# A change to a kernel

A Trainium2 kernel in raw Bass. Each change is traced through the code before it is run; then its result is given, and at the end why.

## The inputs

From the reference program:

~~~python
D_MODEL = 1024
BATCH = 1
SEQ = 1024
DEPTH = 1
DEC_BATCH = 8
DEC_SEQ = 4
PAST_LEN = 4096
PAGE_SIZE = 128
D_CONV = D_MODEL // 2
CONV_WIDTH = 3
N_HEADS = 8
HEAD_DIM = 64
D_ATTN = N_HEADS * HEAD_DIM
Q_BLOCK = 128
FORGET_BIAS_INIT = 3.0
N_MEM = 256
N_XHEADS = 4
XHEAD_DIM = 128
D_XATTN = N_XHEADS * XHEAD_DIM
N_GROUPS = 4
EXPERTS_PER_GROUP = 8
N_EXPERTS = N_GROUPS * EXPERTS_PER_GROUP
TOP_K = 2
D_EXPERT = D_MODEL // 2
ROW_BLOCK = 128
D_IN = 3 * D_CONV + 3 * D_ATTN + N_HEADS + 2 * D_MODEL
RMS_EPS = 1e-6
kernel_name = 'hybrid_conv_fox_hmoe_step'
~~~

The reference program's inputs, by name, type and shape:

~~~text
x_prompt: float32 [1, 1024, 1024]
x_sample: float32 [8, 4, 1024]
cache_k: float32 [1, 320, 128, 8, 64]
cache_v: float32 [1, 320, 128, 8, 64]
cache_logf: float32 [1, 320, 128, 8]
cache_mem_k: float32 [1, 8, 256, 4, 128]
cache_mem_v: float32 [1, 8, 256, 4, 128]
state_conv: float32 [1, 8, 2, 512]
page_table: int32 [8, 32]
mem_prompt: float32 [1, 256, 1024]
norm_mix: float32 [1, 1024]
w_in: float32 [1, 1024, 5128]
b_forget: float32 [1, 8]
conv_w: float32 [1, 3, 512]
conv_b: float32 [1, 512]
w_up_conv: float32 [1, 512, 1024]
w_up_attn: float32 [1, 512, 1024]
w_mix_out: float32 [1, 1024, 1024]
norm_xattn: float32 [1, 1024]
norm_mem: float32 [1, 1024]
w_xq: float32 [1, 1024, 512]
w_xk: float32 [1, 1024, 512]
w_xv: float32 [1, 1024, 512]
w_xo: float32 [1, 512, 1024]
norm_ffn: float32 [1, 1024]
w_router_group: float32 [1, 1024, 4]
w_router_expert: float32 [1, 4, 1024, 8]
w_expert_gate: float32 [1, 32, 1024, 512]
w_expert_up: float32 [1, 32, 1024, 512]
w_expert_down: float32 [1, 32, 512, 1024]
norm_final: float32 [1024]
~~~

## The kernel

This version passes the check below. Parts that the changes do not touch are left out, as marked.

~~~python
from contextlib import ExitStack
import numpy as np
# ... lines 3 to 8 stand in the diff
ALU = mybir.AluOpType
ACT = mybir.ActivationFunctionType
AX = mybir.AxisListType.X
ds = bass.ds
P = 128
D = 1024
KD = D // P
SEQ = 1024
DB, DS = 8, 4
NS = DB * DS
NT = SEQ + NS
PT = SEQ // P
TILES = PT + 1
DC = D // 2
KC = DC // P
H, HD = 8, 64
DA = H * HD
QH = DS * H
PAST, PAGE = 4096, 128
PAGES = PAST // PAGE
# ... lines 29 to 50 left out
C_ID, C_CAUSAL, C_BEFORE, C_PAGES, C_MASK = 0, P, 2 * P, 3 * P, 4 * P
C_DIAG = C_MASK + DB * NS
C_SELQ = C_DIAG + DA
# ... lines 54 to 57 left out
CW = C_TOK + TILES
def constants():
    c = np.zeros((P, CW), np.float32)
    r = np.arange(P)
    c[:, C_ID:C_ID + P] = np.eye(P)
    c[:, C_CAUSAL:C_CAUSAL + P] = np.where(r[None, :] <= r[:, None], 0.0, NEG)
    c[:, C_BEFORE:C_BEFORE + P] = r[:, None] < r[None, :]
    g, j = r // PAGES, r % PAGES
    c[:, C_PAGES:C_PAGES + P] = (g[:, None] == g[None, :]) & (j[:, None] > j[None, :])
# ... lines 67 to 79 stand in the diff
        self.order, self.index, self.count = [], {}, {"act": 0, "dve": 0}
# ... lines 81 to 84 left out
    def bank(self, *tag):
        return self.index[tag] % 8
# ... lines 87 to 96 left out
def build_program(nc, t):
    ctx = ExitStack()
    with ctx:
        top = [16512]
        def area(nbytes):
            at = top[0]
            top[0] += -(-nbytes // 32) * 32
            assert top[0] <= 229344, top[0]
            return at
        def at(name, shape, offset, dt=F32):
            return nc.alloc_sbuf_tensor_at(name, shape, dt, offset=offset).ap()
        def new(name, shape, dt=F32):
            n = 4 if dt != BF16 else 2
            for s in shape[1:]:
                n *= s
            return at(name, shape, area(n), dt)
        def sem(name):
            return ctx.enter_context(nc.semaphore(name))
        consts = new("consts", [P, CW])
# ... lines 116 to 128 stand in the diff
        blke = new("blke", [1, MAXB + 1], I32)
        nblk = new("nblk", [1, 1], I32)
        rowi = new("rowi", [P, 1], I32)
# ... lines 132 to 134 left out
        qs = new("qs", [P, KC, NS])
        ks = new("ks", [P, KC, NS])
        a_norm = area(KD * NT * 4)
        xnT = at("xnT", [P, KD, NT], a_norm)
        a_ring = area(2 * KD * 512 * 4)
        ring = [at(f"ring{s}", [P, KD, 512], a_ring + s * KD * 512 * 4) for s in range(2)]
        a_v = area(TILES * DA * 4)
        a_u = area(KC * UW * 4)
        a_o = area(KC * NT * 4)
        vtok = at("vtok", [P, TILES, DA], a_v)
# ... lines 145 to 148 left out
        a_qk = area(2 * KC * NT * 4)
# ... lines 150 to 166 left out
        def bank(n):
            return ps[n // 2][:, (n % 2) * 512:(n % 2) * 512 + 512]
# ... lines 169 to 172 left out
        pair = at("pair", [P, PT, P], w + 8 * 4096)
        fstat = at("fstat", [P, 4, 4], w + 9 * 4096)
        past = at("past", [P, 2, PAGE * H], a_qk)
# ... lines 176 to 195 stand in the diff
        xr = [at(f"xr{p}", [P, D], w2 + 8448 + p * 4096) for p in range(2)]
        a_x = a_v + TILES * D * 4
        assert a_x + 15600 <= a_qk
# ... lines 199 to 217 left out
        cnt = at("cnt", [P, 4, NE], w + 8 * 4096 + 1120)
# ... lines 219 to 224 stand in the diff
        wd = at("wd", [P, DE // P, D], a_qk)
        xg = at("xg", [P, D], w)
# ... lines 227 to 230 left out
        yb = at("yb", [P, D], w + 8192 + 6144)
        yy = [[at(f"yy{k}{p}", [P, D], a_norm + (2 * k + p) * 4096) for p in range(2)] for k in range(2)]
# ... lines 233 to 239 stand in the diff
        mem_in, halo_in, wfz_in = sem("mem_in"), sem("halo_in"), sem("wfz_in")
# ... lines 241 to 247 left out
        past_in, pgi_in, totals_ready, after_ready, rev_stored = (
            sem(n) for n in ("past_in", "pgi_in", "totals_ready", "after_ready", "rev_stored"))
# ... lines 250 to 254 left out
        fo_full, fo_read = sem("fo_full"), sem("fo_read")
# ... lines 256 to 267 stand in the diff
        ck_in = [sem(f"ck_in{p}") for p in range(2)]
# ... lines 269 to 340 left out
        class Norm:
# ... lines 342 to 348 left out
            def act_stats(self, act, src, wait_src):
                for i in range(self.n):
# ... lines 351 to 354 left out
                    nc.scalar.activation(junk[0:r, :], src(i)[0:r, :], ACT.Square,
                                         accum_out=self.stat[0:r, i:i + 1]).then_inc(self.squared, 1)
# ... lines 357 to 399 left out
        def groups(u):
            i, first = u % PT, (u // PT) * 12 + (u % PT if u % PT < 4 else 2 * (u % PT) - 4)
# ... lines 402 to 404 left out
        LOADS = {"cc": (w3(t["w_in"], O_CC), None), "cx": (w3(t["w_in"], O_CX), None),
# ... lines 406 to 412 left out
        def ring_load(sp, name):
            n = RING_ORDER.index(name)
            src, after = LOADS[name]
# ... lines 416 to 425 left out
        def apart(eng):
            eng.sem_inc(passed, 1)
        block = ctx.enter_context(nc.Block())
        @block.sync
        def _(sp):
            sp.dma_start(consts, t["consts"]).then_inc(consts_in, 16)
# ... lines 432 to 435 left out
            sp.dma_start(gain, t["norm_mix"].to_broadcast([P, D])).then_inc(gain_in, 16)
# ... lines 437 to 445 left out
            sp.dma_start(gain, t["norm_mem"].to_broadcast([P, D])).then_inc(gain_in, 16)
# ... lines 447 to 451 left out
            for p in range(2):
                sp.dma_start(negk[p], neg_d[p:p + 1, 0:SEQ].to_broadcast([P, SEQ])).then_inc(negk_in[p], 16)
            with sp.Fori(1, H // 2) as hp:
                for p in range(2):
                    sp.wait_ge(fs_max, hp * 16 - 8 + 8 * p)
# ... lines 457 to 471 stand in the diff
                        sp.dma_start(kpage[g % 2][:, p, :], t["cache_k"][ds(page, 1)].rearrange("a s d -> (a s) d")
                                     ).then_inc(k_in[g % 2], 16)
            sp.wait_ge(so_full, DB)
            for name in ("ga0", "gb0"):
# ... lines 476 to 481 stand in the diff
            sp.dma_start(gain, t["norm_xattn"].to_broadcast([P, D])).then_inc(gain_in, 16)
# ... lines 483 to 495 left out
            sp.dma_start(gain, t["norm_ffn"].to_broadcast([P, D])).then_inc(gain_in, 16)
# ... lines 497 to 500 left out
            sp.dma_start(gain, t["norm_final"].to_broadcast([P, D])).then_inc(gain_in, 16)
# ... lines 502 to 533 left out
        def _(pe):
# ... lines 535 to 600 left out
            with pe.Fori(0, H // 2) as hp:
                def scores(u, p, i):
# ... lines 603 to 640 left out
                weigh(2 * PT - 1, PT - 1)
                pe.wait_ge(fo_read, hp * 16 + 16)
                for i in range(PT):
# ... lines 644 to 715 stand in the diff
                for k in range(KC):
# ... lines 717 to 760 left out
            for b in range(DB):
# ... lines 762 to 765 left out
                if b % 2:
                    R.pe_free(pe, "ss", b // 2)
                    rows = slice(b // 2 * 32, b // 2 * 32 + 32)
# ... lines 769 to 872 left out
        def _(act):
# ... lines 874 to 881 left out
            for f, n in FN:
                if n < COLS - 1:
                    copy(("cc", f, n), uT[:, f, HALO + n * NC_:HALO + (n + 1) * NC_], lambda b: b[:, 0:NC_])
                else:
# ... lines 886 to 892 stand in the diff
                copy(("k", f, n), kT[:, f, cols_of(n)], lambda b: b[:, 0:NC_])
            act.drain()
            nc.scalar.activation(qs, qT[:, :, SEQ:NT], ACT.Copy)
# ... lines 896 to 899 left out
            nc.scalar.activation(lf[:, 1, :], lf[:, 1, :], ACT.Ln, bias=1.0).then_inc(ln_ready, 1)
# ... lines 901 to 917 left out
            with act.Fori(0, H // 2) as hp:
                def exp(u):
                    act.wait_ge(fs_max, hp * 16 + u + 1)
                    n = (u % PT + 1) * P
                    nc.scalar.activation(prob[u % 2][:, 0:n], prob[u % 2][:, 0:n], ACT.Exp, bias=fstat[:, 1, u % 4:u % 4 + 1],
                                         accum_out=fstat[:, 2, u % 4:u % 4 + 1]).then_inc(fs_exp, 1)
                for p in range(2):
                    nc.scalar.activation(qz[p][p * HD:(p + 1) * HD, :],
                                         qT.rearrange("p c n -> p (c n)")[p * HD:(p + 1) * HD, ds(hp * NT, SEQ)],
                                         ACT.Copy).then_inc(qz_ready, 1)
                exp(0)
                for u, p, i in units():
                    for g, j0, nj in groups(u):
                        if g % 2 == 0:
# ... lines 932 to 934 left out
                            nc.scalar.activation(probT[u % 2][:, j0:j0 + nj, :], bank(4)[:, 0:nj * P].rearrange(
                                "p (j x) -> p j x", j=nj), ACT.Copy).then_inc(ft_act, 1)
                    if u + 1 < 2 * PT:
                        exp(u + 1)
# ... lines 939 to 963 stand in the diff
# ... lines 964 to 972 left out
            XSCALE = XD ** -0.5
            def cross_exp(i):
                act.wait_ge(x_max, i + 1)
                for half in range(2):
                    for h in (2 * half, 2 * half + 1):
                        last = nc.scalar.activation(xp[i % 2][:, h, :], bank(R.bank("xs", i, half))[
                            :, (h % 2) * NMEM:(h % 2 + 1) * NMEM], ACT.Exp, bias=xstat[:, i % 2, 4 + h:5 + h],
                            scale=XSCALE, accum_out=xstat[:, i % 2, 8 + h:9 + h])
                    last.then_inc(R.by["act"], 1)
                act.drain()
                act.sem_inc(x_exp, 1)
# ... lines 984 to 1022 left out
            def copy_results():
                nc.scalar.activation(yb, ps[3][:, :], ACT.Copy).then_inc(d_read, 1)
            act.sem_inc(d_read, 1)
# ... lines 1026 to 1048 left out
        def _(dve):
# ... lines 1050 to 1052 left out
            dve.sem_inc(made_up, 1)
            n_mix.dve_scale(dve, lambda i: resid[:, i, :], 1)
# ... lines 1055 to 1062 stand in the diff
            dve.drain()
            dve.sem_inc(totals_ready, 1)
            nc.vector.memset(after[:, :, :, PAGE - 1:PAGE], 0.0)
            for g in range(2):
                for h in range(H):
                    gates = past[:, g, :].rearrange("p (s h) -> p h s", h=H)[:, h, :]
                    nc.vector.tensor_tensor_scan(after[:, g, h, 0:PAGE - 1][:, ::-1],
                                                 ones[:, 0:1].to_broadcast([P, PAGE - 1]), gates[:, 1:PAGE][:, ::-1],
                                                 0.0, ALU.mult, ALU.add)
            dve.drain()
# ... lines 1073 to 1081 stand in the diff
                last = nc.vector.tensor_copy(samples(uT[:, c, :])[:, :, 0:HALO], bank(R.bank("halo"))[
                    :, c * 2 * DB:(c + 1) * 2 * DB].rearrange("p (b s) -> p b s", b=DB))
            last.then_inc(R.by["dve"], 1)
            for f, n in FN:
# ... lines 1086 to 1088 left out
                if n < COLS - 1:
                    u = uT[:, f, HALO + n * NC_:HALO + (n + 1) * NC_]
                    nc.vector.tensor_tensor(u, b[:, 0:NC_], u, ALU.mult).then_inc(R.by["dve"], 1)
                else:
# ... lines 1093 to 1095 left out
                    nc.vector.tensor_tensor(u, b[:, NC_ - NS:NC_].rearrange("p (b s) -> p b s", b=DB), u,
                                            ALU.mult).then_inc(R.by["dve"], 1)
# ... lines 1098 to 1148 left out
            with dve.Fori(0, H // 2) as hp:
                def biased(u, p, i):
# ... lines 1151 to 1157 left out
                    nc.vector.tensor_tensor_reduce(out=prob[u % 2][:, 0:n], in0=ps[u % 2][:, 0:n], in1=negk[p][:, 0:n],
                                                   scale=1.0, scalar=-3e38, op0=ALU.add, op1=ALU.max,
                                                   accum_out=fstat[:, 0, u % 4:u % 4 + 1])
# ... lines 1161 to 1163 left out
                def divide(u, p, i):
# ... lines 1165 to 1169 left out
                    nc.vector.tensor_scalar(pair[:, i, p * HD:(p + 1) * HD], bank(6 + u % 2)[:, p * HD:(p + 1) * HD],
                                            fstat[:, 3, u % 4:u % 4 + 1], None, ALU.mult).then_inc(fo_read, 1)
                biased(*units()[0])
                for u, p, i in units():
# ... lines 1174 to 1182 left out
                    if u:
# ... lines 1184 to 1248 stand in the diff
                    R.made(dve, y, f, n)
                    nc.vector.tensor_tensor(gate[m][x % 2], bank(R.bank(y, f, n))[:, 0:NC_], gate[m][x % 2], ALU.mult
# ... lines 1251 to 1299 left out
            for b in range(DB):
# ... lines 1301 to 1303 left out
                if b % 2:
                    R.made(dve, "ss", b // 2)
                    rows = slice(b // 2 * 32, b // 2 * 32 + 32)
                    nc.vector.tensor_copy(sp_[rows, :], bank(R.bank("ss", b // 2))[rows, 0:NMEM]).then_inc(R.by["dve"], 1)
# ... lines 1308 to 1310 left out
            nc.vector.tensor_scalar(sxstat[:, 1:2], sxstat[:, 0:1], -(XD ** -0.5), None, ALU.mult).then_inc(sx_max, 1)
# ... lines 1312 to 1314 left out
            nc.vector.tensor_scalar(sp_, sp_, sxstat[:, 3:4], None, ALU.mult).then_inc(sx_norm, 1)
# ... lines 1316 to 1322 left out
            def ffn_free(i):
                R.made(dve, "nffn", i, 1)
# ... lines 1325 to 1330 stand in the diff
            nc.vector.memset(empty[:, :, 0:1], 0)
            nc.vector.memset(empty[:, :, 1:2], 2 * NT)
            dve.drain()
            dve.sem_inc(empty_ready, 1)
# ... lines 1335 to 1337 left out
            nc.vector.tensor_copy(lg[0:NS, PT, :], b[0:NS, PT * 36:TILES * 36]).then_inc(R.by["dve"], 1)
# ... lines 1339 to 1348 left out
            TT(t4[1], gl, over(0, NG), ALU.subtract).then_inc(g_sub, 1)
# ... lines 1350 to 1432 left out
            TT(hh, bank(1), sg, ALU.mult).then_inc(h_ready, 1)
            with dve.Fori(1, n) as b:
# ... lines 1435 to 1440 left out
                TT(hh, bank(1), sg, ALU.mult).then_inc(h_ready, 1)
# ... lines 1442 to 1452 left out
        def _(pool):
# ... lines 1454 to 1458 left out
            pool.wait_ge(pgi_in, 16)
# ... lines 1460 to 1469 stand in the diff
            R.read(pool, "v", TILES - 1)
            store(t["v_prompt"].rearrange("(i p) d -> p i d", p=P), vtok[:, 0:PT, :])
# ... lines 1472 to 1485 left out
            store(t["mv_prompt"].rearrange("(i p) d -> p i d", p=P), memV)
# ... lines 1487 to 1498 stand in the diff
            pool.wait_ge(empty_ready, 1)
# ... lines 1500 to 1514 left out
            with nc.allow_non_contiguous_dma("one number of a row for each partition"):
# ... lines 1516 to 1531 left out
                with pool.Fori(1, n) as b:
# ... lines 1533 to 1543 left out
                    pool.sem_inc(y_free, 1)
# ... lines 1545 to 1563 left out
_OUTS = [("y_prompt", (SEQ, D), (1, SEQ, D)), ("y_sample", (NS, D), (DB, DS, D)),
# ... lines 1565 to 1567 left out
         ("conv_sample", (DB * 2, DC), (1, DB, 2, DC)), ("k_sample", (NS, DA), (1, DB, DS, H, HD)),
# ... lines 1569 to 1575 stand in the diff
    out["cache_logf"] = a["cache_logf"].reshape(-1, PAGE * H)
# ... lines 1577 to 1606 left out
~~~

## The check

Each version is built for the chip and then run in the instruction-level simulator with its race detector on. The run must end, and the outputs must be finite and agree with the reference within bounds. A version can fail by a data race, a semaphore race, a deadlock, NaN or inf, wrong values, a read of memory that it has not written, or a refusal by the build. The simulator fills memory that was never written with NaN and refuses most reads of bytes that still belong to an earlier tile.

## Change 1, to the kernel above

~~~diff
--- before.py
+++ after.py
@@ -3,6 +3,7 @@
 import concourse.bass as bass
 from concourse import mybir
 F32 = mybir.dt.float32
+F32R = mybir.dt.float32r
 BF16 = mybir.dt.bfloat16
 I32 = mybir.dt.int32
 U32 = mybir.dt.uint32
@@ -67,13 +68,19 @@
     qh, s = np.arange(DS * H), np.arange(NS)
     own = (s[None, None, :] // DS == np.arange(DB)[None, :, None]) & (s[None, None, :] % DS <= (qh // H)[:, None, None])
     c[:QH, C_MASK:C_MASK + DB * NS] = np.where(own, 0.0, NEG).reshape(QH, -1)
-    c[:QH, C_DIAG:C_DIAG + DA] = (qh % H)[:, None] == (np.arange(DA) // HD)[None, :]
-    c[:QH, C_SELQ:C_SELQ + DS] = (qh // H)[:, None] == np.arange(DS)[None, :]
+    for part in range(2):
+        rows = slice(part * QH, (part + 1) * QH)
+        c[rows, C_DIAG:C_DIAG + DA] = (qh % H)[:, None] == (np.arange(DA) // HD)[None, :]
+        c[rows, C_SELQ:C_SELQ + DS] = (qh // H)[:, None] == np.arange(DS)[None, :]
     c[:, C_GRP:C_GRP + NE] = np.arange(NE) // EG
     c[:, C_EXP:C_EXP + NE] = np.arange(NE)
     c[:, C_BLK:C_BLK + MAXB] = np.arange(MAXB)
     c[:, C_TOK:C_TOK + TILES] = r[:, None] + P * np.arange(TILES)[None, :]
     return c
+def rev_selectors():
+    r, qh = np.arange(P), np.arange(QH)
+    sel = [(r[:, None] % 8 == g) & (r[:, None] // 8 % H == qh[None, :] % H) for g in range(8)]
+    return np.stack(sel, 1).reshape(P, 8 * QH).astype(np.float32)
 class Results:
     def __init__(self, full, by_act, by_dve):
         self.full, self.by = full, {"act": by_act, "dve": by_dve}
@@ -116,13 +123,12 @@
         ident = consts[:, C_ID:C_ID + P]
         identb = new("identb", [P, P], BF16)
         causalb = new("causalb", [P, P], BF16)
-        gain = new("gain", [P, D])
+        a_gain = area(D * 4)
+        gain = at("gain", [P, D], a_gain)
         ss = new("ss", [P, 6, TILES])
         convp = new("convp", [P, 4 * KC + 1])
         ones = new("ones", [P, 1])
         pages = new("pages", [1, DB * PAGES], I32)
-        beforeb = new("beforeb", [P, P], BF16)
-        onesb = new("onesb", [P, P], BF16)
         wgt = new("wgt", [P, 2, TILES])
         dest = new("dest", [P, 2, TILES], I32)
         pairs = new("pairs", [P, 2, TILES, 2], I32)
@@ -176,20 +182,29 @@
         after = at("after", [P, 2, H, PAGE], a_qk + 8192)
         ptot = at("ptot", [P, 2, H], a_qk + 16384)
         pgi = at("pgi", [P, 2], a_qk + 16384 + 64, I32)
-        kpage = [at(f"kpage{s}", [P, 4, DA], a_qk + s * 8192) for s in range(2)]
-        kpT = [at(f"kpT{s}", [P, KC, 512], a_qk + 16384 + s * 8192) for s in range(2)]
+        after_hi = at("after_hi", [P, 2, H, PAGE], a_qk)
+        kpT_hi = [at(f"kpT_hi{s}", [P, KC, 512], a_qk + s * 8192, F32R) for s in range(2)]
+        kpT_lo = [at(f"kpT_lo{s}", [P, KC, 512], a_qk + 16384 + s * 8192, F32R) for s in range(2)]
         vpage = [at(f"vpage{s}", [P, 4, DA], a_ring + s * 8192) for s in range(4)]
-        rev = at("rev", [QH, PAST], a_v)
+        v_lo = [at(f"v_lo{s}", [P, 4, DA], a_ring + s * 8192, F32R) for s in range(4)]
+        kpage = [at(f"kpage{s}", [P, 4, DA], a_v + s * 8192) for s in range(2)]
+        rev_f = gain[:, 0:512]
+        rev = at("rev", [P, 512], a_gain + 2048, F32R)
         sprob = at("sprob", [QH, PAST + NS], w)
         w2 = w + (PAST + NS) * 4
-        sprobT = at("sprobT", [P, PAGES, QH], w2)
-        snewT = at("snewT", [NS, QH], w2 + 4096)
-        own = at("own", [QH, DA], w2 + 4224)
-        qb = at("qb", [P, KC * (QH + 2)], w2 + 6272)
-        nbias = at("nbias", [QH, DB, NS], w2 + 6848)
-        nd = at("nd", [QH, NS], w2 + 7872)
-        nb = at("nb", [QH, NS], w2 + 8128)
-        sstat = at("sstat", [QH, 24], w2 + 8000)
+        sprobT = at("sprobT", [P, PAGES, 2 * QH], w2, F32R)
+        snewT_f = at("snewT", [NS, 2 * QH], w2 + 8192)
+        snewT = snewT_f.bitcast(F32R)
+        own = at("own", [2 * QH, DA], w2 + 8448)
+        qb = at("qb", [P, KC * (2 * QH + 2)], w2 + 10496, F32R)
+        qb_f = qb.bitcast(F32)
+        nbias = at("nbias", [QH, DB, NS], w2 + 11552)
+        nd = at("nd", [QH, NS], w2 + 12576)
+        nb = at("nb", [QH, 2, NS], w2 + 12704)
+        sstat = at("sstat", [QH, 24], w2 + 12960)
+        srecip = at("srecip", [2 * QH, 1], w2 + 13056)
+        v_hi = [at(f"v_hi{s}", [P, 2, DA], w2 + 13088 + s * 4096, F32R) for s in range(2)]
+        revsel = at("revsel", [P, 8 * QH], a_qk + 32768, F32R)
         upc = at("upc", [P, KC, D], a_v)
         upa = at("upa", [P, KC, D], w)
         gate = [[at(f"gate{m}{p}", [P, NC_], w2 + (2 * m + p) * NC_ * 4) for p in range(2)] for m in range(2)]
@@ -219,6 +234,8 @@
         cnti = at("cnti", [P, NE], w + 8 * 4096 + 1632, I32)
         hot = at("hot", [P, TILES, NE], w + 8 * 4096 + 1760, BF16)
         empty = at("empty", [P, MAXB + 3, 2], w + 8 * 4096 + 2336, I32)
+        beforeb = at("beforeb", [P, P], w + 8 * 4096 + 2784, BF16)
+        onesb = at("onesb", [P, P], w + 8 * 4096 + 3040, BF16)
         bcmp = at("bcmp", [1, MAXB, NE], w)
         bsum = at("bsum", [1, MAXB], w + MAXB * NE * 4)
         wg, wu = ring
@@ -233,7 +250,7 @@
         x3_d = nc.dram_tensor("x3_d", (NT, D), F32, kind="Internal").ap()
         row_d = nc.dram_tensor("row_d", ((MAXB + 3) * BLK, 2), I32, kind="Internal").ap()
         y_d = nc.dram_tensor("y_d", (2 * NT + 1, D), F32, kind="Internal").ap()
-        rev_d = nc.dram_tensor("rev_d", (DB, H, PAST), F32, kind="Internal").ap()
+        rev_d = nc.dram_tensor("rev_d", (DB, 2, H, PAST), F32, kind="Internal").ap()
         neg_d = nc.dram_tensor("neg_d", (H, NT), F32, kind="Internal").ap()
         consts_in, gain_in, gain_used = sem("consts_in"), sem("gain_in"), sem("gain_used")
         x_in = [sem(f"x_in{i}") for i in range(TILES)]
@@ -256,12 +273,14 @@
         fp_full, fp_read = sem("fp_full"), sem("fp_read")
         k_in = [sem(f"k_in{s}") for s in range(2)]
         v_in = [sem(f"v_in{s}") for s in range(4)]
-        rev_in, nd_in, nbias_ready, qb_ready = sem("rev_in"), sem("nd_in"), sem("nbias_ready"), sem("qb_ready")
+        rev_in, revsel_in, nd_in, qb_ready = sem("rev_in"), sem("revsel_in"), sem("nd_in"), sem("qb_ready")
         v_used = sem("v_used")
-        kt_full, kt_act, kt_dve = sem("kt_full"), sem("kt_act"), sem("kt_dve")
-        sc_full, sc_read = sem("sc_full"), sem("sc_read")
+        v_rounded, v_split = sem("v_rounded"), sem("v_split")
+        kt_full = sem("kt_full")
+        kt_hi, kt_lo = sem("kt_hi"), sem("kt_lo")
+        sc_full, sc_low, sc_read = sem("sc_full"), sem("sc_low"), sem("sc_read")
         s_max, s_exp = sem("s_max"), sem("s_exp")
-        t2_full, t2_act, t2_dve = sem("t2_full"), sem("t2_act"), sem("t2_dve")
+        t2_full, t2_hi, t2_lo = sem("t2_full"), sem("t2_hi"), sem("t2_lo")
         so_full, so_read, sx_full, sx_read = sem("so_full"), sem("so_read"), sem("sx_full"), sem("sx_read")
         upc_in, upa_in, mixed = sem("upc_in"), sem("upa_in"), sem("mixed")
         xr_in = [sem(f"xr_in{p}") for p in range(2)]
@@ -457,15 +476,16 @@
                     sp.dma_start(negk[p], neg_d[ds(hp * 2 + p, 1), 0:SEQ].to_broadcast([P, SEQ])
                                  ).then_inc(negk_in[p], 16)
             sp.wait_ge(fp_full, 1 + H // 2)
-            sp.wait_ge(rev_stored, 16 * DB)
+            sp.wait_ge(rev_stored, 16 * 2 * DB)
             for q in range(DS):
                 sp.dma_start(nd[q * H:(q + 1) * H, :], neg_d[:, SEQ:NT]).then_inc(nd_in, 16)
+            sp.dma_start(gain[:, 0:8 * QH], t["revsel"]).then_inc(revsel_in, 16)
             with sp.Fori(0, DB) as b:
-                sp.wait_ge(s_max, b + 1)
-                for q in range(DS):
-                    sp.dma_start(rev[q * H:(q + 1) * H, :], rev_d[ds(b, 1)].rearrange("a h s -> (a h) s")
-                                 ).then_inc(rev_in, 16)
                 for g in range(PAGES // 4):
+                    if g == 2:
+                        sp.wait_ge(s_max, b + 1)
+                        sp.dma_start(rev_f, rev_d[ds(b, 1)].rearrange("a x h (g s) -> (a x h g) s", g=8)
+                                     ).then_inc(rev_in, 16)
                     sp.wait_ge(kt_full, b * 32 + g * 4 + 4)
                     for p in range(4):
                         page = sp.value_load(pages[0:1, ds(b * PAGES + (g * 4 + p), 1)], min_val=0, max_val=N_POOL - 1)
@@ -476,6 +496,7 @@
                 ring_load(sp, name)
             sp.dma_start(upc, t["w_up_conv"].rearrange("(k p) n -> p k n", p=P)).then_inc(upc_in, 16)
             sp.dma_start(upa, t["w_up_attn"].rearrange("(k p) n -> p k n", p=P)).then_inc(upa_in, 16)
+            sp.wait_ge(sx_read, DB + 2)
             for i in range(2):
                 sp.dma_start(xr[i], t["x"][i * P:(i + 1) * P, :]).then_inc(xr_in[i], 16)
             sp.wait_ge(gain_used, 2)
@@ -644,72 +665,99 @@
                     last = nc.tensor.transpose(ps[0][:, i * P:(i + 1) * P], pair[:, i, :], ident)
                 last.then_inc(fp_full, 1)
             pe.wait_ge(fp_read, H // 2)
-            pe.sem_inc(kt_full, 8), pe.sem_inc(v_used, 4)
-            with pe.Fori(0, DB) as b:
-                def turn_keys(g):
-                    pe.wait_ge(k_in[g % 2], b * 256 + 64 * (g // 2 + 1))
-                    for c in range(KC):
-                        if g:
-                            pe.wait_ge(kt_dve if c % 2 else kt_act, b * 16 + 2 * (g - 1) + c // 2 + 1)
-                        for p in range(4):
-                            last = nc.tensor.transpose(bank(c)[:, p * PAGE:(p + 1) * PAGE],
-                                                       kpage[g % 2][:, p, c * P:(c + 1) * P], ident)
-                        last.then_inc(kt_full, 1)
-                def sample_scores(g):
-                    pe.wait_ge(kt_act, b * 16 + 2 * g + 2)
-                    pe.wait_ge(kt_dve, b * 16 + 2 * g + 2)
-                    if g >= 2:
-                        pe.wait_ge(sc_read, b * 9 + g - 1)
-                    for c in range(KC):
-                        last = nc.tensor.matmul(bank(4 + g % 2)[0:QH, :], qb[:, c * QH:(c + 1) * QH], kpT[g % 2][:, c, :],
-                                                start=c == 0, stop=c == KC - 1)
-                    last.then_inc(sc_full, 1)
-                def turn_sample_probs(r):
+            pe.sem_inc(kt_full, 8), pe.sem_inc(v_used, 8)
+            def turn_keys(b, g):
+                pe.wait_ge(k_in[g % 2], b * 256 + 64 * (g // 2 + 1))
+                for c in range(KC):
+                    if not (isinstance(b, int) and b + g == 0):
+                        pe.wait_ge(kt_lo, b * 32 + 4 * (g - 1) + c + 1)
+                    for p in range(4):
+                        last = nc.tensor.transpose(bank(c)[:, p * PAGE:(p + 1) * PAGE],
+                                                   kpage[g % 2][:, p, c * P:(c + 1) * P], ident)
+                    last.then_inc(kt_full, 1)
+            def sample_scores(b, g):
+                pe.wait_ge(kt_lo, b * 32 + 4 * g + 4)
+                if g >= 2:
+                    pe.wait_ge(sc_read, b * 9 + g - 1)
+                out = bank(4 + g % 2)[0:2 * QH, :]
+                for c in range(KC):
+                    for keys in (kpT_hi, kpT_lo):
+                        last = nc.tensor.matmul(out, qb[:, c * 2 * QH:(c + 1) * 2 * QH], keys[g % 2][:, c, :],
+                                                start=c == 0 and keys is kpT_hi, stop=c == KC - 1 and keys is kpT_lo)
+                    if c == 0:
+                        nc.tensor.matmul(out[0:QH, :], revsel[:, g * QH:(g + 1) * QH], rev, start=False, stop=False)
+                last.then_inc(sc_full, 1)
+            def new_scores(b):
+                pe.wait_ge(sx_read, b + 1)
+                for c in range(KC):
+                    last = nc.tensor.matmul(bank(6)[0:2 * QH, 0:NS], qb_f[:, c * 2 * QH:(c + 1) * 2 * QH], ks[:, c, :],
+                                            start=c == 0, stop=c == KC - 1)
+                last.then_inc(sc_full, 1)
+            def turn_sample_probs(b):
+                for r in range(4):
                     pe.wait_ge(s_exp, b * 5 + r + 1)
                     if r >= 2:
-                        pe.wait_ge(t2_dve if r % 2 else t2_act, b * (3 if r % 2 else 2) + 1)
+                        pe.wait_ge(t2_lo, b * 5 + r - 1)
                     apart(pe)
                     for j in range(8):
                         last = nc.tensor.transpose(bank(4 + r % 2)[:, j * QH:(j + 1) * QH],
                                                    sprob[:, (r * 8 + j) * PAGE:(r * 8 + j + 1) * PAGE], ident[0:QH, 0:QH])
                     last.then_inc(t2_full, 1)
-                def weigh_pages(r):
-                    pe.wait_ge(t2_dve if r % 2 else t2_act, b * (3 if r % 2 else 2) + r // 2 + 1)
-                    for g in (2 * r, 2 * r + 1):
-                        pe.wait_ge(v_in[g % 4], b * 128 + 64 * (g // 4 + 1))
-                        for p in range(4):
-                            j = g * 4 + p
-                            last = nc.tensor.matmul(bank(7)[0:QH, :], sprobT[:, j, :], vpage[g % 4][:, p, :],
-                                                    start=j == 0, stop=False)
-                        last.then_inc(v_used, 1)
-                pe.wait_ge(qb_ready, b + 1)
-                turn_keys(0)
-                for g in range(8):
-                    if g < 7:
-                        turn_keys(g + 1)
-                    sample_scores(g)
-                pe.wait_ge(sx_read, b + 1)
-                for c in range(KC):
-                    last = nc.tensor.matmul(bank(6)[0:QH, 0:NS], qb[:, c * QH:(c + 1) * QH], ks[:, c, :],
-                                            start=c == 0, stop=c == KC - 1)
-                last.then_inc(sc_full, 1)
-                turn_sample_probs(0), turn_sample_probs(1), weigh_pages(0)
-                turn_sample_probs(2), weigh_pages(1), turn_sample_probs(3), weigh_pages(2)
                 pe.wait_ge(s_exp, b * 5 + 5)
                 apart(pe)
                 nc.tensor.transpose(bank(6)[0:NS, 64:64 + QH], sprob[:, PAST:PAST + NS], ident[0:QH, 0:QH]
                                     ).then_inc(t2_full, 1)
-                weigh_pages(3)
-                pe.wait_ge(t2_dve, b * 3 + 3)
-                apart(pe)
-                nc.tensor.matmul(bank(7)[0:QH, :], snewT, vtok[0:NS, PT, :], start=False, stop=True).then_inc(so_full, 1)
+            def weigh_pages(b, g):
+                first = g == 0
+                for half in range(2):
+                    pe.wait_ge(v_split, b * 16 + 2 * g + half + 1)
+                    for p in (2 * half, 2 * half + 1):
+                        for values in (v_hi[half][:, p % 2, :], v_lo[g % 4][:, p, :]):
+                            last = nc.tensor.matmul(bank(7)[0:2 * QH, :], sprobT[:, g * 4 + p, :], values, start=first,
+                                                    stop=False)
+                            first = False
+                    last.then_inc(v_used, 1)
+            def weigh_new():
+                nc.tensor.matmul(bank(7)[0:2 * QH, :], snewT_f, vtok[0:NS, PT, :], start=False, stop=True
+                                 ).then_inc(so_full, 1)
+            def pick_own(b):
                 pe.wait_ge(so_read, b + 1)
                 apart(pe)
                 for c in range(KC):
                     last = nc.tensor.matmul(bank(6)[:, 128 + c * DS:128 + (c + 1) * DS], own[:, c * P:(c + 1) * P],
-                                            consts[0:QH, C_SELQ:C_SELQ + DS], start=True, stop=True)
+                                            consts[0:2 * QH, C_SELQ:C_SELQ + DS], start=True, stop=True)
                 last.then_inc(sx_full, 1)
-            pe.wait_ge(sx_read, DB + 1)
+            def sample_step(b, wb, more):
+                pe.wait_ge(qb_ready, b + 1)
+                if wb is not None:
+                    pe.wait_ge(t2_lo, b * 5)
+                for g in range(8):
+                    if g < 7:
+                        turn_keys(b, g + 1)
+                    sample_scores(b, g)
+                    if g == 7:
+                        new_scores(b)
+                    if wb is not None:
+                        weigh_pages(wb, g)
+                if wb is not None:
+                    weigh_new()
+                if more:
+                    turn_keys(b, 8)
+                turn_sample_probs(b)
+                if wb is not None:
+                    pe.wait_ge(t2_lo, b * 5 + 5)
+                    pick_own(wb)
+            turn_keys(0, 0)
+            sample_step(0, None, True)
+            with pe.Fori(0, DB - 2) as b:
+                sample_step(b + 1, b, True)
+            sample_step(DB - 1, DB - 2, False)
+            pe.wait_ge(t2_lo, DB * 5)
+            for g in range(8):
+                weigh_pages(DB - 1, g)
+            weigh_new()
+            pick_own(DB - 1)
+            pe.wait_ge(sx_read, DB + 2)
             pe.wait_ge(upc_in, 16), pe.wait_ge(upa_in, 16)
             def up(tag, weight, src, f, n):
                 R.pe_free(pe, *tag)
@@ -886,7 +934,7 @@
                     copy(("cc", f, n), uT[:, f, HALO + n * NC_:HALO + SEQ], lambda b: b[:, 0:NC_ - NS], last=False)
                     copy(("cc", f, n), samples(uT[:, f, :])[:, :, HALO:], lambda b: b[:, NC_ - NS:NC_].rearrange(
                         "p (b s) -> p b s", b=DB))
-            act.wait_ge(rev_stored, 16 * DB)
+            act.wait_ge(rev_stored, 16 * 2 * DB)
             for f, n in FN:
                 copy(("q", f, n), qT[:, f, cols_of(n)], lambda b: b[:, 0:NC_], scale=HD ** -0.5)
             for f, n in FN:
@@ -939,25 +987,52 @@
                 act.wait_ge(fp_full, hp + 2)
                 nc.scalar.activation(oT.rearrange("p c n -> p (c n)")[:, ds(hp * NT, SEQ)], ps[0][:, :], ACT.Copy
                                      ).then_inc(fp_read, 1)
-            with act.Fori(0, DB) as b:
-                def copy_keys(g):
-                    if g >= 2:
-                        act.wait_ge(sc_full, b * 9 + g - 1)
-                    for c in (0, 2):
-                        act.wait_ge(kt_full, b * 32 + g * 4 + c + 9)
-                        nc.scalar.activation(kpT[g % 2][:, c, :], bank(c), ACT.Copy).then_inc(kt_act, 1)
-                def exp_pages(r):
+            def round_keys(b, g):
+                if g >= 2:
+                    act.wait_ge(sc_full, b * 9 + g - 1)
+                for c in range(KC):
+                    act.wait_ge(kt_full, b * 32 + g * 4 + c + 9)
+                    nc.scalar.activation(kpT_hi[g % 2][:, c, :], bank(c), ACT.Copy).then_inc(kt_hi, 1)
+            def copy_low(b, g):
+                act.wait_ge(sc_full, b * 9 + g + 1)
+                nc.scalar.activation(sprob[:, g * 512:(g + 1) * 512], bank(4 + g % 2)[QH:2 * QH, :], ACT.Copy
+                                     ).then_inc(sc_low, 1)
+            def round_values(b, g):
+                act.wait_ge(v_in[g % 4], b * 128 + 64 * (g // 4 + 1))
+                for half in range(2):
+                    act.wait_ge(v_used, b * 16 + 2 * g + half + 7)
+                    nc.scalar.activation(v_hi[half], vpage[g % 4][:, 2 * half:2 * half + 2, :], ACT.Copy).then_inc(v_rounded, 1)
+            def exp_pages(b):
+                act.wait_ge(s_max, b + 2)
+                for r in range(5):
                     x = sprob[:, r * 1024:(r + 1) * 1024] if r < 4 else sprob[:, PAST:PAST + NS]
                     nc.scalar.activation(x, x, ACT.Exp, bias=sstat[:, 10:11], accum_out=sstat[:, 12 + r:13 + r]
                                          ).then_inc(s_exp, 1)
-                def copy_probs(r):
-                    act.wait_ge(t2_full, b * 5 + r + 1)
-                    nc.scalar.activation(sprobT[:, r * 8:(r + 1) * 8, :], bank(4)[:, 0:8 * QH].rearrange(
-                        "p (j x) -> p j x", j=8), ACT.Copy).then_inc(t2_act, 1)
+                    if r:
+                        round_probs(b, r - 1)
+            def round_probs(b, r):
+                act.wait_ge(t2_full, b * 5 + r + 1)
+                if r < 4:
+                    nc.scalar.activation(sprobT[:, r * 8:(r + 1) * 8, 0:QH], bank(4 + r % 2)[:, 0:8 * QH].rearrange(
+                        "p (j x) -> p j x", j=8), ACT.Copy).then_inc(t2_hi, 1)
+                else:
+                    nc.scalar.activation(snewT[:, 0:QH], bank(6)[0:NS, 64:64 + QH], ACT.Copy).then_inc(t2_hi, 1)
+            def sample_step(b, wb):
+                round_keys(b, 0)
                 for g in range(8):
-                    copy_keys(g)
-                act.wait_ge(s_max, b + 2)
-                exp_pages(0), exp_pages(1), copy_probs(0), exp_pages(2), exp_pages(3), exp_pages(4), copy_probs(2)
+                    if g < 7:
+                        round_keys(b, g + 1)
+                    if wb is not None:
+                        round_values(wb, g)
+                    copy_low(b, g)
+                exp_pages(b)
+                round_probs(b, 4)
+            sample_step(0, None)
+            with act.Fori(0, DB - 2) as b:
+                sample_step(b + 1, b)
+            sample_step(DB - 1, DB - 2)
+            for g in range(8):
+                round_values(DB - 1, g)
             for x, (f, n) in enumerate(FN8):
                 for m, name in enumerate(("ga", "gb")):
                     if x >= 2:
@@ -1055,8 +1130,6 @@
             dve.wait_ge(consts_in, 48)
             nc.vector.tensor_copy(identb, ident)
             nc.vector.tensor_copy(causalb, consts[:, C_CAUSAL:C_CAUSAL + P])
-            nc.vector.tensor_copy(beforeb, consts[:, C_BEFORE:C_BEFORE + P])
-            nc.vector.memset(onesb, 1.0)
             dve.wait_ge(past_in, 32)
             for g in range(2):
                 nc.vector.tensor_reduce(ptot[:, g, :], past[:, g, :].rearrange("p (s h) -> p h s", h=H), AX, ALU.add)
@@ -1073,9 +1146,12 @@
             for g in range(2):
                 R.made(dve, "later", g)
                 nc.vector.tensor_tensor(after[:, g], after[:, g], bank(R.bank("later", g))[:, 0:H].unsqueeze(2)
-                                        .to_broadcast([P, H, PAGE]), ALU.add).then_inc(after_ready, 1)
+                                        .to_broadcast([P, H, PAGE]), ALU.add)
             dve.drain()
             dve.sem_inc(R.by["dve"], 2)
+            nc.vector.tensor_copy(after_hi.bitcast(F32R), after)
+            dve.drain()
+            nc.vector.tensor_tensor(after.bitcast(F32R), after, after_hi, ALU.subtract).then_inc(after_ready, 1)
             R.made(dve, "halo")
             nc.vector.memset(uT[:, :, 0:HALO], 0.0)
             for c in range(KC):
@@ -1184,65 +1260,105 @@
                         divide(*units()[u - 1])
                 divide(*units()[2 * PT - 1])
             dve.wait_ge(fp_full, 1 + H // 2)
-            nc.vector.memset(qb, 0.0)
+            nc.vector.tensor_scalar(qb, consts[:, 0:KC * (2 * QH + 2)], 0.0, None, ALU.mult)
+            dve.wait_ge(revsel_in, 16)
+            nc.vector.tensor_copy(revsel, gain[:, 0:8 * QH])
             dve.wait_ge(nd_in, 16 * DS)
             nc.vector.tensor_tensor(nbias, consts[0:QH, C_MASK:C_MASK + DB * NS].rearrange("p (b s) -> p b s", b=DB),
                                     nd.unsqueeze(1).to_broadcast([QH, DB, NS]), ALU.add)
             dve.drain()
             dve.sem_inc(s_max, 1), dve.sem_inc(sx_read, 1)
-            with dve.Fori(0, DB) as b:
-                def copy_keys(g):
-                    if g >= 2:
-                        dve.wait_ge(sc_full, b * 9 + g - 1)
-                    for c in (1, 3):
-                        dve.wait_ge(kt_full, b * 32 + g * 4 + c + 9)
-                        nc.vector.tensor_copy(kpT[g % 2][:, c, :], bank(c)).then_inc(kt_dve, 1)
-                def bias_scores(g):
+            def place_queries(b):
+                for half in range(2):
+                    r = slice(half * HD, (half + 1) * HD)
+                    hi, lo = (qb[r, :].rearrange("p (c x) -> p c x", c=KC)[:, :, part * QH + half:part * QH + half + 25:H]
+                              for part in range(2))
+                    nc.vector.tensor_copy(hi, qs[r, :, ds(b * DS, DS)])
+                    dve.drain()
+                    nc.vector.tensor_tensor(lo, qs[r, :, ds(b * DS, DS)], hi, ALU.subtract)
+                dve.wait_ge(rev_in, b * 16 + 16)
+                apart(dve)
+                nc.vector.tensor_copy(rev, rev_f)
+                dve.drain()
+                dve.sem_inc(qb_ready, 1)
+            def split_keys(b, g):
+                for c in range(KC):
+                    dve.wait_ge(kt_hi, b * 32 + g * 4 + c + 1)
+                    nc.vector.tensor_tensor(kpT_lo[g % 2][:, c, :], bank(c), kpT_hi[g % 2][:, c, :], ALU.subtract
+                                            ).then_inc(kt_lo, 1)
+            def split_values(b, g):
+                for half in range(2):
+                    two = slice(2 * half, 2 * half + 2)
+                    dve.wait_ge(v_rounded, b * 16 + 2 * g + half + 1)
+                    nc.vector.tensor_tensor(v_lo[g % 4][:, two, :], vpage[g % 4][:, two, :], v_hi[half], ALU.subtract
+                                            ).then_inc(v_split, 1)
+            def join_scores(b, g):
+                if g < 8:
+                    dve.wait_ge(sc_low, b * 8 + g + 1)
+                    apart(dve)
+                    out, hi, lo = sprob[:, g * 512:(g + 1) * 512], bank(4 + g % 2)[0:QH, :], sprob[:, g * 512:(g + 1) * 512]
+                else:
                     dve.wait_ge(sc_full, b * 9 + g + 1)
                     apart(dve)
-                    if g < 8:
-                        out, scores, bias = sprob[:, g * 512:(g + 1) * 512], bank(4 + g % 2)[0:QH, :], rev[:, g * 512:(g + 1) * 512]
+                    out, hi, lo = sprob[:, PAST:PAST + NS], bank(6)[0:QH, 0:NS], nb[:, 1, :]
+                    nc.vector.tensor_tensor(lo, bank(6)[QH:2 * QH, 0:NS], nb[:, 0, :], ALU.add)
+                    dve.drain()
+                nc.vector.tensor_tensor_reduce(out=out, in0=hi, in1=lo, scale=1.0, scalar=-3e38, op0=ALU.add,
+                                               op1=ALU.max, accum_out=sstat[:, g:g + 1]).then_inc(sc_read, 1)
+            def divide_own(b):
+                dve.wait_ge(so_full, b + 1)
+                nc.vector.scalar_tensor_tensor(own, bank(7)[0:2 * QH, :], srecip, consts[0:2 * QH, C_DIAG:C_DIAG + DA],
+                                               ALU.mult, ALU.mult).then_inc(so_read, 1)
+            def split_probs(b):
+                for r in range(5):
+                    dve.wait_ge(t2_hi, b * 5 + r + 1)
+                    if r < 4:
+                        nc.vector.tensor_tensor(sprobT[:, r * 8:(r + 1) * 8, QH:2 * QH], bank(4 + r % 2)[:, 0:8 * QH].rearrange(
+                            "p (j x) -> p j x", j=8), sprobT[:, r * 8:(r + 1) * 8, 0:QH], ALU.subtract).then_inc(t2_lo, 1)
                     else:
-                        out, scores = sprob[:, PAST:PAST + NS], bank(6)[0:QH, 0:NS]
-                        bias = nb
-                    nc.vector.tensor_tensor_reduce(out=out, in0=scores, in1=bias, scale=1.0, scalar=-3e38, op0=ALU.add,
-                                                   op1=ALU.max, accum_out=sstat[:, g:g + 1]).then_inc(sc_read, 1)
-                def copy_probs(r):
-                    dve.wait_ge(t2_full, b * 5 + r + 1)
-                    nc.vector.tensor_copy(sprobT[:, r * 8:(r + 1) * 8, :], bank(5)[:, 0:8 * QH].rearrange(
-                        "p (j x) -> p j x", j=8)).then_inc(t2_dve, 1)
-                for half in range(2):
-                    r = slice(half * HD, (half + 1) * HD)
-                    last = nc.vector.tensor_copy(qb[r, :].rearrange("p (c x) -> p c x", c=KC)[:, :, half:half + 25:H],
-                                                 qs[r, :, ds(b * DS, DS)])
-                dve.drain()
-                dve.sem_inc(qb_ready, 1)
-                copy_keys(0)
-                dve.wait_ge(rev_in, b * 64 + 64)
-                for g in range(8):
-                    if g < 7:
-                        copy_keys(g + 1)
-                    bias_scores(g)
-                nc.vector.tensor_copy(nb, nbias.rearrange("p b s -> p (b s)")[:, ds(b * NS, NS)])
-                dve.drain()
-                bias_scores(8)
-                dve.drain()
-                nc.vector.tensor_reduce(sstat[:, 9:10], sstat[:, 0:9], AX, ALU.max)
-                dve.drain()
-                nc.vector.tensor_scalar(sstat[:, 10:11], sstat[:, 9:10], -1.0, None, ALU.mult).then_inc(s_max, 1)
-                copy_probs(1), copy_probs(3)
-                dve.wait_ge(t2_full, b * 5 + 5)
-                nc.vector.tensor_copy(snewT, bank(6)[0:NS, 64:64 + QH]).then_inc(t2_dve, 1)
+                        nc.vector.tensor_tensor(snewT[:, QH:2 * QH], bank(6)[0:NS, 64:64 + QH], snewT[:, 0:QH], ALU.subtract
+                                                ).then_inc(t2_lo, 1)
                 nc.vector.tensor_reduce(sstat[:, 17:18], sstat[:, 12:17], AX, ALU.add)
                 dve.drain()
-                nc.vector.reciprocal(sstat[:, 18:19], sstat[:, 17:18])
-                dve.drain()
-                dve.wait_ge(so_full, b + 1)
-                nc.vector.scalar_tensor_tensor(own, bank(7)[0:QH, :], sstat[:, 18:19], consts[0:QH, C_DIAG:C_DIAG + DA],
-                                               ALU.mult, ALU.mult).then_inc(so_read, 1)
+                nc.vector.reciprocal(srecip[0:QH, :], sstat[:, 17:18])
+                nc.vector.reciprocal(srecip[QH:2 * QH, :], sstat[:, 17:18])
+                dve.drain()
+            def take_output(b):
                 dve.wait_ge(sx_full, b + 1)
                 nc.vector.tensor_copy(oT[:, :, ds(b * DS + SEQ, DS)], bank(6)[:, 128:128 + KC * DS].rearrange(
                     "p (c s) -> p c s", c=KC)).then_inc(sx_read, 1)
+            def sample_step(b, wb):
+                place_queries(b)
+                split_keys(b, 0)
+                for g in range(8):
+                    if g < 7:
+                        split_keys(b, g + 1)
+                    if wb is not None:
+                        split_values(wb, g)
+                    join_scores(b, g)
+                nc.vector.tensor_copy(nb[:, 0, :], nbias.rearrange("p b s -> p (b s)")[:, ds(b * NS, NS)])
+                dve.drain()
+                join_scores(b, 8)
+                dve.drain()
+                nc.vector.tensor_reduce(sstat[:, 9:10], sstat[:, 0:9], AX, ALU.max)
+                dve.drain()
+                nc.vector.tensor_scalar(sstat[:, 10:11], sstat[:, 9:10], -1.0, None, ALU.mult).then_inc(s_max, 1)
+                if wb is not None:
+                    divide_own(wb)
+                    dve.drain()
+                split_probs(b)
+                if wb is not None:
+                    take_output(wb)
+                else:
+                    dve.sem_inc(sx_read, 1)
+            sample_step(0, None)
+            with dve.Fori(0, DB - 2) as b:
+                sample_step(b + 1, b)
+            sample_step(DB - 1, DB - 2)
+            for g in range(8):
+                split_values(DB - 1, g)
+            divide_own(DB - 1)
+            take_output(DB - 1)
             for x, (f, n) in enumerate(FN8):
                 for m, (name, y) in enumerate((("ga", "yc"), ("gb", "ya"))):
                     R.read(dve, name, f, n)
@@ -1325,6 +1441,8 @@
                 dve.wait_ge(x3_stored[i % 2], 16 * (i // 2 + 1))
             n_ffn.dve_scale(dve, lambda i: resid[:, i, :], 4, ffn_free)
             nc.vector.memset(lg, 0.0)
+            nc.vector.tensor_copy(beforeb, consts[:, C_BEFORE:C_BEFORE + P])
+            nc.vector.memset(onesb, 1.0)
             for k in range(2):
                 for a in range(2):
                     nc.vector.tensor_scalar(pairs[:, k, :, a], consts[:, C_TOK:C_TOK + TILES], float(k * a * NT), None, ALU.add)
@@ -1460,10 +1578,11 @@
             for g in range(2):
                 pool.indirect_dma_start(past[:, g, :], None, t["cache_logf"],
                                         bass.IndirectOffsetOnAxis(ap=pgi[:, g:g + 1].bitcast(U32), axis=0)).then_inc(past_in, 16)
-            pool.wait_ge(after_ready, 2)
+            pool.wait_ge(after_ready, 1)
             for b in range(DB):
-                pool.dma_start(rev_d[b].rearrange("h (j s) -> j h s", j=PAGES),
-                               after[b % 4 * PAGES:(b % 4 + 1) * PAGES, b // 4]).then_inc(rev_stored, 16)
+                for part, split in enumerate((after_hi, after)):
+                    pool.dma_start(rev_d[b, part].rearrange("h (j s) -> j h s", j=PAGES),
+                                   split[b % 4 * PAGES:(b % 4 + 1) * PAGES, b // 4]).then_inc(rev_stored, 16)
             R.read(pool, "tail")
             store(t["conv_prompt"], tail[0:2, :])
             store(t["conv_sample"], tail[2:2 + 2 * DB, :])
@@ -1487,12 +1606,12 @@
             pool.wait_ge(consts_in, 48)
             with pool.Fori(0, DB) as b:
                 for g in range(PAGES // 4):
-                    pool.wait_ge(v_used, b * 8 + g + 1)
+                    pool.wait_ge(v_used, b * 16 + 2 * g + 2)
                     for p in range(4):
                         page = pool.value_load(pages[0:1, ds(b * PAGES + (g * 4 + p), 1)], min_val=0, max_val=N_POOL - 1)
                         pool.dma_start(vpage[g % 4][:, p, :], t["cache_v"][ds(page, 1)].rearrange("a s d -> (a s) d")
                                        ).then_inc(v_in[g % 4], 16)
-            pool.wait_ge(sx_read, DB + 1)
+            pool.wait_ge(sx_read, DB + 2)
             for i in range(TILES):
                 pool.wait_ge(n_ffn.scaled, i + 1)
                 pool.dma_start(x3_d[i * P:i * P + rows_of(i), :], xs[i % 2][0:rows_of(i), :]).then_inc(x3_stored[i % 2], 16)
@@ -1569,7 +1688,7 @@
          ("v_sample", (NS, DA), (1, DB, DS, H, HD)), ("lf_sample", (NS, H), (1, DB, DS, H))]
 def lay_out(a):
     a = {k: np.asarray(v) for k, v in a.items()}
-    out = {"consts": constants()}
+    out = {"consts": constants(), "revsel": rev_selectors()}
     out["x"] = np.concatenate([a["x_prompt"].reshape(SEQ, D), a["x_sample"].reshape(NS, D)])
     for k in ("cache_k", "cache_v"):
         out[k] = a[k].reshape(-1, PAGE, H * HD)
~~~

### Trace

1. Diff, in order.
- F32R is added. C_DIAG and C_SELQ are filled on rows 0–63; `rev_selectors` makes [128, 256].
- `gain` gets an address; `beforeb`/`onesb` move to w+8*4096+2784 and +3040, written late.
- Layout: `after_hi` over `past`; `kpT_hi`/`kpT_lo` at a_qk; `kpage` at a_v; `rev_f`/`rev` in gain; `v_lo` over `vpage`; `v_hi`, `srecip` and a larger `qb` after w2; `revsel` at a_qk+32768.
- `rev_d` gains a hi/lo axis. Semaphores kt_hi/lo, sc_low, v_rounded, v_split, t2_hi/lo are new.
- SP: revsel load, rev load at g == 2, added sx_read wait. PE, ACT, DVE: the sample loop is pipelined, batch b's scores beside batch b-1's values. Pool: 16 rev stores, new v_used waits.

2. Layout in bytes. `qb` is 4*66*4 = 1056: 10496 → 11552. `nbias` 1024 → 12576, `nd` 128 → 12704, `nb` 256 → 12960, `sstat` 96 → 13056, `srecip` to 13060, `v_hi` 13088 → 21280. kpT_lo ends at a_qk+32768; `revsel` takes 1024 and ends at 33792 = 2*4*1056*4, exactly a_qk's size. `kpage` covers a_v 0–16383, and `vtok[:, PT]` starts at 16384, so the new V rows survive. w's end is left out; w2+21280 is w+37792, and no total can be formed.

3. Forget-gate split. Is `past` still needed when `after_hi` overwrites it? The scans finish before `dve.drain()`, and `after_hi` is written after that. A second drain precedes the in-place subtraction, which increments after_ready once; pool waits for 1. Stores number 8*2, and SP and ACT both wait for 16*2*DB = 256. Rev rows are x*64+h*8+g; the selector tests r%8 == g and r//8%8 == head, so hi and lo add. Values agree.

4. Staging in `gain`. The revsel DMA has no gain_used wait beside it. Is the old gain still being read? SP has waited `fp_full, 1 + H // 2`, PE work that follows DVE's attention output. The memory norm's lines are left out; by the SP order its gain load precedes attention. DVE reads staging after revsel_in, then drains and raises s_max to 1. SP loads rev_f for b after s_max b+1: b=0 follows the staging read, b=1 follows step 0's place_queries. `rev` is rewritten only after DVE has waited sc_full b*9+9, so PE has finished with it, and with `qb`.

5. Query placement. Column 66c+32*part+half+8q, seen from slice start 64c, is 2c+half+8q+32*part: the right head and query. The zero fill multiplies constants by 0.0, and constants are loaded.

6. Key pipeline. kt_full starts at 8; SP waits b*32+4g+4, meaning turn g-2 is done. b=0,g=2: 12. turn_keys(b,8) waits k_in[0] at b*256+320, the first group of b+1, and kt_lo b*32+28+c+1, group 7 split. Banks 0–3 are rewritten only after kt_lo, which follows ACT's and DVE's reads. kpT slot g%2 is reused after sc_full b*9+g-1, score g-2; for g=0,1 of the next step ACT has already passed copy_low(b-1,7).

7. Scores. Bank 4+g%2 holds hi rows 0–31 and lo rows 32–63. The first kpT_hi matmul starts both quadrants; the revsel matmul has start=False on the first quadrant, inside the same group. copy_low moves the low rows to sprob, sc_low b*8+g+1 lets DVE join, and sc_read b*9+g-1 frees the bank for g+2. At g=0,1 of a later step PE has waited t2_lo b*5, so the transposed probabilities are out of banks 4 and 5. Does copy_low overwrite sprob still being transposed? ACT passed round_probs(b-1,4), whose t2_full b*5 covers every transpose.

8. Values. Initial v_used is 8. Pool's 2g+2 at g=4 is 10 = 8 plus group 0's two halves. ACT's 2g+half+7 at g=1, half=0 is 9: group 0's first half weighed, so v_hi[0] is free. At b=7,g=7,half=1 it is 134 = 8+7*16+14, the previous use. `v_lo` overwrites `vpage` in place only after v_rounded, so ACT has read it. Bank 7 starts once, by `first`, and mixes f32r with a final fp32 product of matching operand types.

9. Probability exchange, a possible cycle. ACT: exp 0, exp 1, round 0, exp 2, round 1, exp 3, round 2. PE r=2 wants s_exp 3 and t2_lo 1; DVE gives t2_lo 1 after round 0. Round 2 then has its transpose. DVE's divide_own before split_probs needs so_full, issued by PE ahead of these transposes. No cycle.

10. sprobT and snewT of b-1 are overwritten by round_probs(b,r), which waits for transposes issued after weigh_new. The Trainium skill's TensorE page says MATMULs complete in program order, so those reads have ended. `srecip` is rewritten after divide_own and a drain.

11. Bank 6 and sx_read. Initial 1, step 0 adds 1, steps 1–7 add 7, the tail adds 1: 10 = DB+2 on SP, PE and pool. new_scores(1) needs 2, new_scores(2) needs 3 from take_output(0). pick_own waits t2_lo b*5+5, so ACT and DVE have left bank 6. The four starts there accumulate nothing.

12. Operand rules. join_scores has one PSUM and one SBUF input; the pairs of SBUF inputs share a start quadrant; no two PSUM inputs appear. The PSUM skill page's limit of one PSUM tensor input is kept, and all PSUM access is by TensorE, ScalarE or VectorE.

13. Late reuse. `xr` at w2+8448 covers `own`; the added sx_read DB+2 follows the last pick_own. Ring and `upc` loads follow so_full 8. `beforeb` starts at 2784; `empty`, from 2336, fits while MAXB+3 ≤ 56, and 2112 pairs in 128-row blocks over 32 experts suggest about 48. Both tables are written before the DVE drain for empty_ready.

14. Weighing. The riskiest new access is `own` under `xr` and gain as staging; the first closes with `sp.wait_ge(sx_read, DB + 2)`, the second with fp_full and s_max. The end of w, the memory norm's place and the value of MAXB are among the unseen points. No failure follows from the printed lines, so a pass is forecast.

Verdict before the run: it passes the check (chance of passing: 77 in 100).

### Result

The version passed the check.

## Why change 1 passed

A near version was refused by the build:

~~~text
AssertionError: memset: ap has dtype dt.float32r, which MEMSET cannot write (the compiler back end fails NEFF generation with NCC_IXCG864, an ISA check); memset a float32 bitcast of the access pattern instead, ap.bitcast(dt.float32), which fills it with the constant's float32 bits (a float32r matmul truncates the low 12 mantissa bits of whatever the tile holds)
  line 1723, in kernel: build_program(nc, t)
  line 1123, in build_program: @block.vector
  line 1263, in _: nc.vector.memset(qb, 0.0)
~~~

From that version to this one:

~~~diff
--- before.py
+++ after.py
@@ -1261,5 +1261,5 @@
                 divide(*units()[2 * PT - 1])
             dve.wait_ge(fp_full, 1 + H // 2)
-            nc.vector.memset(qb, 0.0)
+            nc.vector.tensor_scalar(qb, consts[:, 0:KC * (2 * QH + 2)], 0.0, None, ALU.mult)
             dve.wait_ge(revsel_in, 16)
             nc.vector.tensor_copy(revsel, gain[:, 0:8 * QH])
~~~

The version holds. The near version shows one place where it could have broken: zeroing `qb`, which the change now allocates as `F32R`. There `nc.vector.memset(qb, 0.0)` was refused, and the message states the deciding rule: MEMSET cannot write a float32r access pattern, and the compiler back end rejects it as well.

The passing version differs only in that line. It writes the same zeros with `nc.vector.tensor_scalar(qb, consts[:, 0:KC * (2 * QH + 2)], 0.0, None, ALU.mult)`, whose output may be float32r. The input spans 4 * 66 = 264 columns, as `qb` does: the identity, the causal block and eight columns of `C_BEFORE`. DVE has already passed `dve.wait_ge(consts_in, 48)`. The product is zero only if `NEG` is finite; its definition is left out, and the finite outputs agree with that.

The zeros matter because `place_queries` fills, in each slice and each half of the partitions, only the hi and lo columns of the one head that lies there, while `sample_scores` and `new_scores` read all 64 columns of every slice. Later batches rewrite the same columns, so one fill suffices.

The overlays are held by waits or drains, such as `sp.wait_ge(sx_read, DB + 2)` before `xr` lands on `own`. Removing such a wait was not run.

On a chip. No chip run of this version is shown, and a pass in the simulator leaves that open.

The trace in hindsight. Step 7 is false in a detail: it says that `sc_read` at b*9+g-1 frees the bank for g+2, but in `sample_scores` that count means that join g-2 is done, which frees the bank for group g. The wait itself is right, so the forecast stands. Step 5 came nearest to the near version's fault: "The zero fill multiplies constants by 0.0" covers the values and the load, but never asks why a multiply stands where a memset stood. Step 12 checks PSUM inputs and quadrants, not the dtype that an instruction may write. Steps 6 to 11 carry the forecast; the values recounted include 320, 134 and 10. Step 2's end of `w`, step 4's memory norm and step 13's "about 48" rest on left-out lines or a guess; the pass settles that the space fits and that no race was reported.

To carry over. When a buffer is retyped to float32r for a matmul, check every instruction that writes it, the one-time zero fill included, for whether that instruction may write float32r: memset may not.
